# A change to a kernel

A Trainium2 kernel in raw Bass. Each change is traced through the code before it is run; then its result is given, and at the end why.

## The inputs

From the reference program:

~~~python
D_MODEL = 1024
BATCH = 1
SEQ = 1024
DEPTH = 1
DEC_BATCH = 1
DEC_SEQ = 32
PAST_LEN = 256
CHUNK = 64
Q_BLOCK = 128
N_HEADS = 8
QK_NOPE = 64
QK_ROPE = 32
V_HEAD = 64
KV_LORA = 256
Q_LORA = 768
D_ATTN = N_HEADS * V_HEAD
D_CONV = 512
CONV_W = 3
D_MIX = D_ATTN + D_CONV
D_IN_PROJ = Q_LORA + KV_LORA + QK_ROPE + 3 * D_CONV
D_FF = ((8 * D_MODEL + 3 * 256 - 1) // (3 * 256)) * 256
ROPE_THETA = 10000.0
EPS = 1e-6
SM_SCALE = (QK_NOPE + QK_ROPE) ** -0.5
kernel_name = "hybrid_mla_shortconv_streaming_step"
_drawn_inputs = setup_inputs
def setup_inputs(seed: int = 0) -> dict:
    key = jax.random.key(seed)
    ks = jax.random.split(key, 24)
    def nrm(k, shape, s):
        return jax.random.normal(k, shape, jnp.float32) * s
    return {
        "x_prompt": nrm(ks[0], (BATCH, SEQ, D_MODEL), 1.0),
        "x_sample": nrm(ks[1], (DEC_BATCH, DEC_SEQ, D_MODEL), 1.0),
        "c_prompt": nrm(ks[2], (BATCH, D_MODEL), 1.0),
        "c_sample": nrm(ks[3], (DEC_BATCH, D_MODEL), 1.0),
        "cache_kv_latent": nrm(ks[4], (DEPTH, DEC_BATCH, PAST_LEN, KV_LORA), 1.0),
        "cache_k_rope": nrm(ks[5], (DEPTH, DEC_BATCH, PAST_LEN, QK_ROPE), 1.0),
        "state_conv": nrm(ks[6], (DEPTH, DEC_BATCH, CONV_W - 1, D_CONV), 0.5),
        "w_ada": nrm(ks[7], (DEPTH, D_MODEL, 6 * D_MODEL), 0.5 * D_MODEL ** -0.5),
        "b_ada": nrm(ks[8], (DEPTH, 6 * D_MODEL), 0.02),
        "norm_mix_g": 1.0 + nrm(ks[9], (DEPTH, D_MODEL), 0.02),
        "w_in": nrm(ks[10], (DEPTH, D_MODEL, D_IN_PROJ), D_MODEL ** -0.5),
        "q_norm_g": 1.0 + nrm(ks[11], (DEPTH, Q_LORA), 0.02),
        "w_uq": nrm(ks[12], (DEPTH, Q_LORA, N_HEADS * (QK_NOPE + QK_ROPE)), Q_LORA ** -0.5),
        "kv_norm_g": 1.0 + nrm(ks[13], (DEPTH, KV_LORA), 0.02),
        "w_ukv": nrm(ks[14], (DEPTH, KV_LORA, N_HEADS * (QK_NOPE + V_HEAD)), KV_LORA ** -0.5),
        "conv_w": nrm(ks[15], (DEPTH, CONV_W, D_CONV), CONV_W ** -0.5),
        "conv_b": nrm(ks[16], (DEPTH, D_CONV), 0.02),
        "w_out": nrm(ks[17], (DEPTH, D_MIX, D_MODEL), D_MIX ** -0.5),
        "norm_ffn_g": 1.0 + nrm(ks[18], (DEPTH, D_MODEL), 0.02),
        "w_gate": nrm(ks[19], (DEPTH, D_MODEL, D_FF), D_MODEL ** -0.5),
        "w_up": nrm(ks[20], (DEPTH, D_MODEL, D_FF), D_MODEL ** -0.5),
        "w_down": nrm(ks[21], (DEPTH, D_FF, D_MODEL), D_FF ** -0.5),
        "final_norm_g": 1.0 + nrm(ks[22], (D_MODEL,), 0.02),
    }
def setup_inputs(seed=0):
    import zlib
    import numpy as np
    out = dict(_drawn_inputs(seed))
    spreads = {}
    factors = {'cache_kv_latent': 3.052,
     'cache_k_rope': 6.111,
     'state_conv': 3.357,
     'q_norm_g': 8.0,
     'w_uq': 2.837,
     'conv_b': 8.0,
     'norm_ffn_g': 8.0,
     'final_norm_g': 2.815}
    for name, (base, spread) in spreads.items():
        noise = np.random.default_rng([zlib.crc32(name.encode()), seed]).standard_normal(out[name].shape)
        drawn = base * np.exp(spread * noise) if base else spread * noise
        out[name] = __import__('jax').numpy.asarray(drawn.astype(out[name].dtype))
    for name, factor in factors.items():
        out[name] = (out[name] * factor).astype(out[name].dtype)
    return out
~~~

## The kernel

This version passes the check below. Parts that the changes do not touch are left out, as marked.

~~~python
from contextlib import ExitStack
import numpy as np
import concourse.bass as bass
from concourse import mybir
F32 = mybir.dt.float32
F32R = mybir.dt.float32r
ALU = mybir.AluOpType
ACT = mybir.ActivationFunctionType
AX_X = mybir.AxisListType.X
P = 128
D = 1024
KD = D // P
S = 1024
SD = 32
T = S + SD
NCH = 3
CH = T // NCH
PAST = 256
TK = S + PAST + SD
HEADS = 8
NOPE, ROPE, VH = 64, 32, 64
HALF = ROPE // 2
KVR, QR = 256, 768
KQ, KKV = QR // P, KVR // P
# ... lines 25 to 30 left out
EPS = 1e-6
SCALE = float(NOPE + ROPE) ** -0.5
# ... lines 33 to 39 left out
V_BADA, V_NMIX, V_QG, V_KVG, V_CW, V_CB, V_FFN, V_FIN, V_C, V_ST, V_END = (
# ... lines 41 to 47 left out
S_AOUT = S_CQ + KQ
S_FFN = S_AOUT + 4
# ... lines 50 to 55 left out
G_CKV = G_COUT + KD
# ... lines 57 to 70 stand in the diff
def unit_of(u):
    e, t = UNIT_ORDER[u]
    if t < UNITS - 1:
        return e, P * t, P, 0, P * (t + 1), [(v, P) for v in range(t + 1)]
    return e, S, SD, S, PAST + SD, [(8, P), (9, P), (10, SD)]
def build(nc, x_prompt, x_sample, c_prompt, c_sample, cache_kv_latent, cache_k_rope, state_conv,
# ... lines 77 to 80 left out
    with ctx:
        U = T * 4
        start = nc.sbuf_base
        ctx.enter_context(nc.sbuf_tensor("arena", [P, ARENA // 4], F32))
        def at(name, shape, dt, off):
            size = 4 * int(np.prod(shape[1:]))
            assert off % 32 == 0 and off + size <= ARENA, (name, off, size)
            return nc.alloc_sbuf_tensor_at(name, shape, dt, offset=ARENA0 + off)
        ARENA0 = -(-start // 32) * 32
        X = at("X", [P, KD, T], F32, 0)
# ... lines 91 to 94 left out
        COS = at("COS", [P, T], F32, o)
        SIN = at("SIN", [P, T], F32, o + U)
        PTS = at("PTS", [P, 2, KD * P], F32, o)
        IDENT = at("IDENT", [P, P], F32, o + 2 * U)
        ONES = at("ONES", [P, P], F32, o + 2 * U + 512)
        VEC = at("VEC", [P, P], F32, o + 2 * U + 1024)
        CS = at("CS", [P, KD, 2], F32, o + 2 * U + 1536)
        MOD = at("MOD", [P, 48, 2], F32, o + 2 * U + 1600)
# ... lines 103 to 106 left out
        SUM = at("SUM", [P, 2], F32, o + 2 * U + 2176)
        RCP = at("RCP", [P, 2], F32, o + 2 * U + 2208)
# ... lines 109 to 114 stand in the diff
        YH = at("YH", [P, NJ, T], F32R, B + 16 * U)
        YL = at("YL", [P, NJ, T], F32R, B + 20 * U)
        ADA0 = at("ADA0", [P, KD, 16 * P], F32, B)
        XN = at("XN", [P, KD, T], F32, B + 16 * U)
# ... lines 119 to 122 left out
        CC = at("CC", [P, T], F32, B + 24 * U + 4256)
        BB = at("BB", [P, T], F32, B + 25 * U + 4256)
# ... lines 125 to 130 stand in the diff
        o = B + 24 * U + 5248
        SQ2 = at("SQ2", [P, T], F32, o)
        SSK = at("SSK", [P, T], F32, o + U)
# ... lines 134 to 140 stand in the diff
        KT = [at(f"KT{e}", [P, TK], F32, o + 5248 * e) for e in range(2)]
        QT = [at(f"QT{e}", [P, T], F32, o + 10496 + U * e) for e in range(2)]
        o = o + 10496 + 2 * U
        V = at("V", [P, 11, P], F32, o)
        WQP = at("WQP", [P, KQ, 2, NOPE], F32, o + 5632)
        WKP = at("WKP", [P, KKV, 2, NOPE], F32, o + 8704)
        WVP = at("WVP", [P, KKV, 2, VH], F32, o + 10752)
# ... lines 148 to 150 left out
        QF = at("QF", [P, T], F32, o)
        PL = at("PL", [P, 2, KVR], F32, o + U)
        PK = at("PK", [P, 2, ROPE], F32, o + U + 2048)
# ... lines 154 to 159 stand in the diff
        SS3 = at("SS3", [P, T], F32, B + 2 * U)
        TT3 = at("TT3", [P, 2, T], F32, B + 3 * U)
        H2H = at("H2H", [P, KD, T], F32R, B + 16 * U)
        H2L = at("H2L", [P, KD, T], F32R, B + 24 * U)
        AH = at("AH", [P, 4, T], F32R, B + 5 * U)
        AL = at("AL", [P, 4, T], F32R, B + 9 * U)
# ... lines 166 to 172 stand in the diff
            return ctx.enter_context(nc.semaphore(name))
# ... lines 174 to 179 left out
        x_turned = sem("x_turned")
        x_kept_dve = sem("x_kept_dve")
        x_kept_act = sem("x_kept_act")
        cond_ready = sem("cond_ready")
        square_summed = sem("square_summed")
# ... lines 185 to 190 stand in the diff
        ada_used = sem("ada_used")
# ... lines 192 to 196 left out
        squared = sem("squared")
        summed = sem("summed")
        dev_ready = sem("dev_ready")
        rstd_ready = sem("rstd_ready")
        h_scaled = sem("h_scaled")
        h_full = sem("h_full")
        h_hi = sem("h_hi")
        h_lo = sem("h_lo")
# ... lines 205 to 209 left out
        y_lo = sem("y_lo")
# ... lines 211 to 226 stand in the diff
        rows_turned = sem("rows_turned")
# ... lines 228 to 230 left out
        q_full = sem("q_full")
        k_full = sem("k_full")
        v_full = sem("v_full")
        q_kept = sem("q_kept")
        k_kept = sem("k_kept")
        v_kept = sem("v_kept")
        rope_loaded = sem("rope_loaded")
# ... lines 238 to 251 left out
        y_ready = sem("y_ready")
        y_turned = sem("y_turned")
        y_kept_dve = sem("y_kept_dve")
        y_kept_act = sem("y_kept_act")
        states_stored = sem("states_stored")
        x_loaded = [sem(f"x_loaded{n}") for n in range(4)]
        ada0_loaded = [sem(f"ada0_loaded{n}") for n in range(4)]
        ada_loaded = [sem(f"ada_loaded{n}") for n in range(2)]
        raw_loaded = [sem(f"raw_loaded{n}") for n in range(2)]
# ... lines 261 to 267 stand in the diff
        wout = w_out[0].rearrange("(k p) m -> p k m", p=P)
# ... lines 269 to 275 left out
        def chunks(g, rows=slice(0, P)):
            b = NCH * (g % 2)
            return PS[rows, b:b + NCH, 0:CH]
        def in_chunks(ap):
            return ap.rearrange("p (n c) -> p n c", n=NCH)
# ... lines 281 to 284 left out
        def tile_of(buf, k):
            return buf[:, k, :] if isinstance(k, int) else \
                buf[:, bass.ds(k, 1), :].rearrange("p a t -> p (a t)")
        def wait_filled(eng, g, dyn=0):
            eng.wait_ge(ps_full[g % 2], dyn + (g // 2 + 1))
        def wait_kept(eng, g, dyn=0):
            eng.wait_ge(ps_free[g % 2], dyn + (g // 2 + 2))
        def wait_loaded(eng, s, dyn=0):
            eng.wait_ge(raw_loaded[s % 2], 16 * dyn + 16 * (s // 2 + 1))
        @block.sync
        def _(sp):
# ... lines 296 to 340 left out
                load_slot(S_AOUT + n, wout[:, 0:NJ, n * 2 * P:(n + 1) * 2 * P], k=NJ)
# ... lines 342 to 368 stand in the diff
            for n in range(2, 4):
# ... lines 370 to 382 left out
            for n in range(UNITS):
# ... lines 384 to 394 stand in the diff
            pe.sem_inc(q_full, 1)
            pe.sem_inc(v_full, 1)
# ... lines 397 to 409 left out
            def ada(n, bank, col, dyn=0):
                pe.wait_ge(acc_ready, 2 * dyn + (2 * n + 6))
                for m in range(2):
                    for st in range(2):
                        mm = pe.matmul(PS[:, bank, bass.ds(col + (2 * m + st), 1)], ACC[:, st, m * P:(m + 1) * P],
                                       ONES[:, 0:1], start=True, stop=True)
                mm.then_inc(ada_used, 1)
            def begin_slot(s, dyn=0):
# ... lines 418 to 436 stand in the diff
                return [{n: w[:, n, m * P:(m + 1) * P] for n in range(k)} for w in hi_lo(s, k)]
            def total(g, ss, tiles_summed):
                pe.wait_ge(summed, tiles_summed)
                begin_group(g)
                for n in range(NCH):
# ... lines 442 to 447 stand in the diff
                for n in range(UNITS):
                    r = P if n < KD else SD
                    mm = pe.matmul(PS[:, NCH * (g % 2) + n // 4, (n % 4) * P:(n % 4) * P + r],
# ... lines 451 to 457 stand in the diff
                    pe.wait_ge(x_kept_dve, UNITS)
# ... lines 459 to 466 stand in the diff
                for n in range(6):
                    begin_slot(n, 3 * i)
# ... lines 469 to 487 left out
            with pe.Fori(0, KQ // 2) as i:
                for n in range(2):
# ... lines 490 to 496 stand in the diff
                    pe.transpose(PS[:, 6, (2 * f + n) * P:(2 * f + n + 1) * P], PL[:, n, f * P:(f + 1) * P], IDENT[:])
                for q in range(2):
# ... lines 499 to 515 stand in the diff
                for k in range(KQ):
                    for n in range(NCH):
# ... lines 518 to 525 stand in the diff
            pe.wait_ge(past_kept, 3)
            for n in range(UNITS):
                r = P if n < KD else SD
                col = n * P if n < KD else S + PAST
                if n >= 2:
                    pe.wait_ge(rows_kept, n - 1)
                for f in range(KKV):
                    pe.transpose(PS[0:r, 6 + n % 2, f * P:(f + 1) * P], LAT[:, f, col:col + r], IDENT[:])
                pe.transpose(PS[0:r, 6 + n % 2, KVR:KVR + 48], KR[0:48, col:col + r], IDENT[0:48, 0:48])\
# ... lines 535 to 540 stand in the diff
                pe.wait_ge(o_kept, PAIR_UNITS * j + 1)
                for n in range(4):
                    for k in range(KKV):
                        mm = pe.matmul(PS[:, 3 + n, 0:TK // 4], WKP[:, k].rearrange("p e d -> p (e d)"),
# ... lines 545 to 603 left out
            with pe.Fori(0, 2) as i:
                for n in range(2):
                    begin_slot(S_AOUT + n, i)
                    for m in range(2):
# ... lines 608 to 621 stand in the diff
                    begin_slot(s + n, dyn_s)
# ... lines 623 to 646 stand in the diff
                wait_loaded(act, s, dyn)
                wait_filled(act, g, dyn_g)
                act.activation(WH[:, s % 2, :], RAW[:, s % 2, :], ACT.Copy).then_inc(w_hi, 1)
# ... lines 650 to 678 left out
            for k in range(KD):
                act.wait_ge(h_scaled, k + 1)
                for st, t in ((0, slice(0, S)), (1, slice(S, T))):
# ... lines 682 to 687 stand in the diff
            def modulate(tt, hh, a, shift, n):
                for k in range(KD):
                    act.wait_ge(h_scaled, KD * n + k + 1)
# ... lines 691 to 717 left out
            for n in range(KQ):
                split_hi(S_CQ + n + 1, G_CQ + n - 1)
                keep(G_CQ + n, CQ[:, n, :])
# ... lines 721 to 727 stand in the diff
                act.activation(WQR[:, :, q], WQ[:].rearrange("p k (h c) -> p k h c", h=HEADS)[:, :, :, c:c + HALF],
                               ACT.Copy).then_inc(wq_rotary, 1)
# ... lines 730 to 736 left out
            for n in range(UNITS):
# ... lines 738 to 741 left out
                act.activation(LO[r, n % 2, :], PS[r, 6 + n % 2, 0:KVR], ACT.Copy)
                act.activation(KO[r, n % 2, :].rearrange("p (q d) -> p q d", q=2),
# ... lines 744 to 753 stand in the diff
                    if u >= 2:
                        act.wait_ge(p_turned, PAIR_UNITS * j + (u - 1))
                    src = PS[0:nq, 2 * (u % 2):2 * (u % 2) + 2, :].rearrange("p b k -> p (b k)")[:, 0:nk]
# ... lines 757 to 776 left out
            for m in range(KD):
                if m % 2 == 0:
                    split_hi(S_AOUT + m // 2 + 1, G_AOUT + m - 1)
# ... lines 780 to 791 stand in the diff
                        act.activation(in_chunks(SG[:, n // 2, :]), chunks(g + n), ACT.Silu)\
                            .then_inc(ps_free[(g + n) % 2], 1)
# ... lines 794 to 801 left out
            split_hi(S_LAST + 1, G_LAST - 1)
            for m in range(KD):
# ... lines 804 to 816 stand in the diff
            dve.sem_inc(y_full, 1)
            dve.sem_inc(y_lo, 1)
            dve.sem_inc(a_full, 2)
            dve.sem_inc(o_kept, 1)
            dve.sem_inc(exp_done, 1)
            dve.sem_inc(pt_kept, 1)
            for n in range(2):
# ... lines 824 to 829 stand in the diff
            for n in range(UNITS):
                r = P if n < KD else SD
                dve.wait_ge(x_turned, n + 1)
# ... lines 833 to 835 left out
            def add_square(ss, sq, sums, done=0):
                dve.wait_ge(squared, sums)
                dve.wait_ge(summed, done)
                dve.tensor_tensor(ss[:], ss[:], sq, ALU.add).then_inc(summed, 1)
            dve.wait_ge(square_summed, UNITS)
# ... lines 841 to 846 stand in the diff
                    .then_inc(ps_free[g % 2], 1)
            def invert(ss, n):
                dve.wait_ge(dev_ready, n + 1)
                dve.reciprocal(ss[:], ss[:]).then_inc(rstd_ready, 1)
                dve.wait_ge(rstd_ready, n + 1)
# ... lines 852 to 857 left out
            def scales(a, sc, gain):
                for st in range(2):
# ... lines 860 to 865 stand in the diff
            for k in range(KD):
                dve.tensor_tensor(XN[:, k, :], X[:, k, :], PS[:, 0:NCH, :].rearrange("p n c -> p (n c)")[:, 0:T],
# ... lines 868 to 873 stand in the diff
            dve.wait_ge(scales_ready, 2)
            def split_lo(s, dyn=0):
                dve.wait_ge(w_hi, 2 * dyn + (s + 1))
                dve.tensor_tensor(WL[:, s % 2, :], RAW[:, s % 2, :], WH[:, s % 2, :].bitcast(F32), ALU.subtract)\
                    .then_inc(w_lo, 1)
            split_lo(0)
            def normed(tt, ss, hh, hl, n):
                def rest(k):
                    dve.wait_ge(h_hi, KD * n + k + 1)
                    dve.tensor_tensor(hl[:, k, :], tt[:, k % 2, :], hh[:, k, :].bitcast(F32), ALU.subtract)\
                        .then_inc(h_lo, 1)
# ... lines 885 to 891 stand in the diff
            for k in range(KD):
# ... lines 893 to 898 left out
                dve.tensor_tensor(HL[:, k, :], XN[:, k, :], HH[:, k, :].bitcast(F32), ALU.subtract).then_inc(h_lo, 1)
            dve.wait_ge(h_lo, KD)
# ... lines 901 to 916 stand in the diff
                    split_lo(n + 1, 3 * i)
# ... lines 918 to 996 left out
            for rows, op in ((lo, ALU.subtract), (up, ALU.add)):
                for t, off in ((slice(0, S), 0), (slice(S, T), PAST)):
                    k = KR[rows, t.start + off:t.stop + off]
                    dve.tensor_tensor(k, k, TR[rows, t], op).then_inc(k_rope_step, 1)
            variance(SSK, G_NKV, KVR)
# ... lines 1002 to 1039 stand in the diff
            for e, rows in ((0, (64, 96)), (1, (0, 32))):
                for q in range(2):
# ... lines 1042 to 1047 stand in the diff
                    dve.tensor_copy(KT[e][rows, :].rearrange("p (n c) -> p n c", n=4), PS[rows, 3:7, 0:TK // 4])\
# ... lines 1049 to 1095 left out
            with dve.Fori(0, 2) as i:
                for n in range(2):
                    split_lo(S_AOUT + n + 1, i)
                    for m in range(2):
                        add_gated(G_AOUT + 2 * n + m, G1, 4 * i + (2 * n + m), 2 * i)
# ... lines 1101 to 1112 stand in the diff
                        wait_kept(dve, g + n - 1, dyn_g)
                        wait_filled(dve, g + n, dyn_g)
# ... lines 1115 to 1134 left out
            for m in range(KD):
                add_gated(G_LAST + m, G2, m)
# ... lines 1137 to 1160 stand in the diff
                    h = 2 * j + e
                    ins = pool.tensor_copy(WQP[:, :, e, :], WQ[:, :, bass.ds(h * (NOPE + ROPE), NOPE)])
# ... lines 1163 to 1201 left out
~~~

## The check

Each version is built for the chip and then run in the instruction-level simulator with its race detector on. The run must end, and the outputs must be finite and agree with the reference within bounds. A version can fail by a data race, a semaphore race, a deadlock, NaN or inf, wrong values, a read of memory that it has not written, or a refusal by the build. The simulator fills memory that was never written with NaN and refuses most reads of bytes that still belong to an earlier tile.

## Change 1, to the kernel above

~~~diff
--- before.py
+++ after.py
@@ -57,14 +57,14 @@
 G_KR = G_CKV + KKV
 G_NKV = G_KR + 1
 G_CQ = G_NKV + 1
-G_NQ = G_CQ + KQ
-G_X1 = G_NQ + 1
-G_AOUT = G_X1 + 2
+G_XA = G_CQ + KQ
+G_NQ = G_XA + 1
+G_XB = G_NQ + 1
+G_AOUT = G_XB + 1
 G_N2 = G_AOUT + KD
 G_FFN = G_N2 + 1
 G_LOOP = G_FFN + 4
 G_LAST = G_LOOP + 12 * (NG - 1)
-G_FIN = G_LAST + 8
 UNITS = 9
 PAIR_UNITS = 2 * UNITS
 UNIT_ORDER = [it for n in range(UNITS) for it in ((0, (UNITS - 1 - n) % UNITS), (1, (n - 1) % UNITS))]
@@ -109,6 +109,7 @@
         ST = at("ST", [P, NJ, 2 * (CW - 1)], F32, o + 2 * U + 2240)
         MS = at("MS", [P, UNITS + 7], F32, o + 2 * U + 2304)
         RT = at("RT", [P, UNITS + 7], F32, o + 2 * U + 2368)
+        ZERO = RT[:, UNITS + 6:UNITS + 7]
         B = o + 2 * U + 2432
         HH = at("HH", [P, KD, T], F32R, B)
         HL = at("HL", [P, KD, T], F32R, B + 8 * U)
@@ -125,6 +126,7 @@
         GG = at("GG", [P, T + 4], F32, B + 26 * U + 4256)
         ADA = at("ADA", [P, 2, KD, 2 * P], F32, B + 28 * U + 4256)
         ACC = at("ACC", [P, 2, 2 * P], F32, B + 28 * U + 4256 + 16384)
+        ACC0 = at("ACC0", [P, 2, 2, 4 * P], F32, B + 24 * U)
         CQ = at("CQ", [P, KQ, T], F32, B + 16 * U)
         CKV = at("CKV", [P, KKV, T], F32, B + 22 * U)
         KR = at("KR", [P, TK], F32, B + 24 * U)
@@ -134,7 +136,6 @@
         SSQ = at("SSQ", [P, T], F32, o + 2 * U)
         TR = at("TR", [P, T], F32, o + 3 * U)
         WQ = at("WQ", [P, KQ, QR], F32, o + 4 * U)
-        QROT = at("QROT", [P, 2, T], F32, B)
         WKV = at("WKV", [P, KKV, HEADS * (NOPE + VH)], F32, B)
         LAT = at("LAT", [P, KKV, TK], F32, B + 2 * U)
         o = B + 2 * U + 10496
@@ -154,6 +155,8 @@
         LO = at("LO", [P, 2, KVR], F32, o + U + 2304)
         KO = at("KO", [P, 2, ROPE], F32, o + U + 4352)
         WQR = at("WQR", [P, KQ, 2, HEADS, HALF], F32, o + U + 4608)
+        QROT = at("QROT", [P, 2, T], F32, B + 22 * U)
+        RSQ = at("RSQ", [P, T], F32, B + 28 * U + 1024)
         PP = at("PP", [P, 2, D], F32, B + 22 * U)
         AOL = at("AOL", [P, NJ, T], F32R, B + 24 * U)
         SQ3 = at("SQ3", [P, 2, T], F32, B)
@@ -166,7 +169,7 @@
         SG = at("SG", [P, 2, T], F32, B + 13 * U)
         SQ4 = at("SQ4", [P, 2, T], F32, B + 16 * U)
         SS4 = at("SS4", [P, T], F32, B + 18 * U)
-        ORW = at("ORW", [P, 2, D], F32, B + 19 * U)
+        ORW = at("ORW", [P, 4, D], F32, B + 19 * U)
         PS = ctx.enter_context(nc.psum_tensor("PS", [P, 8, 512], F32))
         rope_dram = nc.dram_tensor("q_rope_rows", [2, P, T], F32, kind="Internal").ap()
         def sem(name):
@@ -185,6 +188,8 @@
         tok_var = sem("tok_var")
         tok_dev = sem("tok_dev")
         tok_rstd = sem("tok_rstd")
+        totals_ready = sem("totals_ready")
+        acc0_ready = sem("acc0_ready")
         ada0_used = sem("ada0_used")
         acc_step = sem("acc_step")
         acc_ready = sem("acc_ready")
@@ -211,16 +216,17 @@
         states_kept = sem("states_kept")
         k_rope_step = sem("k_rope_step")
         lat_ready = sem("lat_ready")
-        q_ready = sem("q_ready")
         wq_loaded = sem("wq_loaded")
         wkv_loaded = sem("wkv_loaded")
         past_loaded = sem("past_loaded")
         past_turned = sem("past_turned")
         past_kept = sem("past_kept")
         zeroed = sem("zeroed")
+        wq_scaled = sem("wq_scaled")
         wq_rotary = sem("wq_rotary")
         pool_zeroed = sem("pool_zeroed")
         mask_loaded = sem("mask_loaded")
+        q_part = sem("q_part")
         q_rope_step = sem("q_rope_step")
         rope_stored = sem("rope_stored")
         k_rope_copied = sem("k_rope_copied")
@@ -261,7 +267,7 @@
         ps_full = [sem(f"ps_full{n}") for n in range(2)]
         ps_free = [sem(f"ps_free{n}") for n in range(2)]
         rows_stored = [sem(f"rows_stored{n}") for n in range(2)]
-        y_stored = [sem(f"y_stored{n}") for n in range(2)]
+        y_stored = [sem(f"y_stored{n}") for n in range(4)]
         block = ctx.enter_context(nc.Block())
         win = w_in[0].rearrange("(k p) m -> p k m", p=P)
         wada = w_ada[0].rearrange("(k p) m -> p k m", p=P)
@@ -342,27 +348,27 @@
             wait_filled(sp, G_CQ + KQ - 1)
             sp.dma_start(PL[:], cache_kv_latent[0, 0].rearrange("(n p) m -> p n m", p=P)).then_inc(past_loaded, 16)
             sp.dma_start(PK[:], cache_k_rope[0, 0].rearrange("(n p) m -> p n m", p=P)).then_inc(past_loaded, 16)
+            sp.dma_start(WKV[:], w_ukv[0].rearrange("(k p) m -> p k m", p=P)).then_inc(wkv_loaded, 16)
             sp.wait_ge(pool_zeroed, 4)
             for e, row in ((0, 80), (1, 16)):
                 sp.dma_start(QT[e][row:row + KD, :], c_qmask).then_inc(mask_loaded, 16)
                 sp.dma_start(KT[e][row:row + KD, :], c_kmask).then_inc(mask_loaded, 16)
+            sp.wait_ge(q_rope_step, 6)
+            for q in range(2):
+                sp.dma_start(rope_dram[q], QROT[:, q]).then_inc(rope_stored, 16)
+            sp.wait_ge(rope_stored, 32)
+            def load_rope(first_row):
+                for e, rows in ((0, (64, 96)), (1, (0, 32))):
+                    for q in range(2):
+                        sp.dma_start(QT[e][rows[q]:rows[q] + HALF, :],
+                                     rope_dram[q, bass.ds(first_row + HALF * e, HALF), :]).then_inc(rope_loaded, 16)
+            load_rope(0)
             for n in range(UNITS):
                 sp.wait_ge(rows_kept, n + 1)
                 r, dst, kdst = (slice(0, P), lat_p, kr_p) if n < KD else (slice(0, SD), lat_s, kr_s)
                 t = slice(n * P, (n + 1) * P) if n < KD else slice(0, SD)
                 sp.dma_start(dst[0, 0, t, :], LO[r, n % 2]).then_inc(rows_stored[n % 2], 16)
                 sp.dma_start(kdst[0, 0, t, :], KO[r, n % 2]).then_inc(rows_stored[n % 2], 16)
-            sp.wait_ge(q_rope_step, 4)
-            for q in range(2):
-                sp.dma_start(rope_dram[q], QROT[:, q]).then_inc(rope_stored, 16)
-            sp.wait_ge(rope_stored, 32)
-            sp.dma_start(WKV[:], w_ukv[0].rearrange("(k p) m -> p k m", p=P)).then_inc(wkv_loaded, 16)
-            def load_rope(first_row):
-                for e, rows in ((0, (64, 96)), (1, (0, 32))):
-                    for q in range(2):
-                        sp.dma_start(QT[e][rows[q]:rows[q] + HALF, :],
-                                     rope_dram[q, bass.ds(first_row + HALF * e, HALF), :]).then_inc(rope_loaded, 16)
-            load_rope(0)
             with sp.Fori(1, NJ) as j:
                 sp.wait_ge(s_full, PAIR_UNITS * j)
                 load_rope(2 * HALF * j)
@@ -384,11 +390,12 @@
                 sp.wait_ge(y_kept_dve, n + 1)
                 sp.wait_ge(y_kept_act, n + 1)
                 dst = y_prompt[0, n * P:(n + 1) * P, :] if n < KD else y_sample[0]
-                sp.dma_start(dst, ORW[0:P if n < KD else SD, n % 2]).then_inc(y_stored[n % 2], 16)
+                sp.dma_start(dst, ORW[0:P if n < KD else SD, n % 4]).then_inc(y_stored[n % 4], 16)
             sp.wait_ge(states_stored, 16 * 2 * NJ)
             for n in range(2):
                 sp.wait_ge(rows_stored[n], 32 * (5 - n))
-                sp.wait_ge(y_stored[n], 16 * (5 - n))
+            for n in range(4):
+                sp.wait_ge(y_stored[n], 16 * len(range(n, UNITS, 4)))
         @block.tensor
         def _(pe):
             pe.sem_inc(ada_used, 1)
@@ -418,19 +425,21 @@
                 pe.wait_ge(w_lo, 2 * dyn + (s + 3))
             def begin_group(g, dyn=0):
                 pe.wait_ge(ps_free[g % 2], dyn + (g // 2 + 1))
+            def step(g, weights, moving, k, first, last):
+                b = NCH * (g % 2)
+                for w, xs in ((weights[0][k], moving), (weights[1][k], moving[:1])):
+                    for n in range(NCH):
+                        for x in xs:
+                            mm = pe.matmul(PS[:, b + n, 0:CH], w, x[k][:, n * CH:(n + 1) * CH],
+                                           start=(first and w is weights[0][k] and x is xs[0]),
+                                           stop=(last and w is weights[1][k]))
+                if last:
+                    mm.then_inc(ps_full[g % 2], 1)
             def product(g, weights, moving, ks, before=None):
-                b = NCH * (g % 2)
                 for k in ks:
                     if before:
                         before(k)
-                    for w, xs in ((weights[0][k], moving), (weights[1][k], moving[:1])):
-                        for n in range(NCH):
-                            for x in xs:
-                                mm = pe.matmul(PS[:, b + n, 0:CH], w, x[k][:, n * CH:(n + 1) * CH],
-                                               start=(k == 0 and w is weights[0][k] and x is xs[0]),
-                                               stop=(k == ks[-1] and w is weights[1][k]))
-                mm.then_inc(ps_full[g % 2], 1)
-                return mm
+                    step(g, weights, moving, k, k == 0, k == ks[-1])
             def cut(pair, first=0):
                 return [{k: buf[:, first + k, :] for k in range(buf.shape[1] - first)} for buf in pair]
             def weights_of(s, k=KD, m=0):
@@ -442,6 +451,13 @@
                     mm = pe.matmul(PS[:, NCH * (g % 2) + n, 0:CH], ONES[:], ss[:, n * CH:(n + 1) * CH],
                                    start=True, stop=True)
                 mm.then_inc(ps_full[g % 2], 1)
+            def token_totals(bank, col, ss, tiles_summed):
+                pe.wait_ge(summed, tiles_summed)
+                for n in range(UNITS):
+                    r = P if n < KD else SD
+                    mm = pe.matmul(PS[0:r, bank, col + n:col + n + 1], ss[:, n * P:n * P + r], ONES[:, 0:1],
+                                   start=True, stop=True)
+                mm.then_inc(totals_ready, 1)
             def spread(g, norm):
                 pe.wait_ge(tok_rstd, norm)
                 begin_group(g)
@@ -451,7 +467,7 @@
                                    RT[0:r, n:n + 1].broadcast_to([r, P]), IDENT[0:r, 0:r], start=True, stop=True)
                 mm.then_inc(ps_full[g % 2], 1)
             pe.wait_ge(cond_ready, 1)
-            for m in range(16):
+            for m in (0, 1, 2, 3, 8, 9, 10, 11):
                 if m % 4 == 0:
                     pe.wait_ge(ada0_loaded[m // 4], 16)
                 if m == 2:
@@ -459,8 +475,15 @@
                     pe.wait_ge(x_kept_act, UNITS)
                     spread(G_N1, 1)
                 for k in range(KD):
-                    mm = pe.matmul(PS[:, 6, 2 * m:2 * m + 2], ADA0[:, k, m * P:(m + 1) * P], CS[:, k, :],
-                                   start=(k == 0), stop=(k == KD - 1))
+                    pe.matmul(PS[:, 6, 2 * m:2 * m + 2], ADA0[:, k, m * P:(m + 1) * P], CS[:, k, :],
+                              start=(k == 0), stop=(k == KD - 1))
+            for c in range(2):
+                pe.wait_ge(acc0_ready, 2 * c + 2)
+                for m in range(4):
+                    for st in range(2):
+                        col = 2 * (4 * (2 * c + 1) + m) + st
+                        mm = pe.matmul(PS[:, 6, col:col + 1], ACC0[:, c, st, m * P:(m + 1) * P], ONES[:, 0:1],
+                                       start=True, stop=True)
             mm.then_inc(ada0_used, 1)
             h = cut((HH, HL))
             with pe.Fori(0, 2) as i:
@@ -490,7 +513,19 @@
                     begin_slot(S_CQ + n, i)
                     begin_group(G_CQ + n, i)
                     product(G_CQ + n, weights_of(S_CQ + n), h, range(KD))
-            total(G_NQ, SSQ, 7)
+            pe.wait_ge(wq_rotary, 2)
+            for q, g in enumerate((G_XA, G_XB)):
+                begin_group(g)
+                for k in range(KQ):
+                    if q == 0 and k == KQ - 1:
+                        wait_kept(pe, G_CQ + k)
+                    for n in range(NCH):
+                        mm = pe.matmul(PS[:, NCH * (g % 2) + n, 0:CH],
+                                       WQR[:, k, q].rearrange("p h c -> p (h c)"),
+                                       CQ[:, k, n * CH:(n + 1) * CH], start=(k == 0), stop=(k == KQ - 1))
+                mm.then_inc(ps_full[g % 2], 1)
+                if q == 0:
+                    total(G_NQ, SSQ, 7)
             pe.wait_ge(past_loaded, 32)
             for n in range(2):
                 for f in range(KKV):
@@ -499,17 +534,6 @@
                     mm = pe.transpose(PS[0:HALF, 7, (2 * q + n) * P:(2 * q + n + 1) * P],
                                       PK[:, n, q * HALF:(q + 1) * HALF], IDENT[:])
             mm.then_inc(past_turned, 1)
-            pe.wait_ge(wq_rotary, 2)
-            for q in range(2):
-                begin_group(G_X1 + q)
-                for k in range(KQ):
-                    if q == 0:
-                        pe.wait_ge(q_ready, k + 1)
-                    for n in range(NCH):
-                        mm = pe.matmul(PS[:, NCH * ((G_X1 + q) % 2) + n, 0:CH],
-                                       WQR[:, k, q].rearrange("p h c -> p (h c)"),
-                                       CQ[:, k, n * CH:(n + 1) * CH], start=(k == 0), stop=(k == KQ - 1))
-                mm.then_inc(ps_full[(G_X1 + q) % 2], 1)
             def query_product(j):
                 pe.wait_ge(wqp_ready, j + 1)
                 pe.wait_ge(exp_done, PAIR_UNITS * j + 1)
@@ -518,8 +542,7 @@
                         mm = pe.matmul(PS[:, n, 0:CH], WQP[:, k].rearrange("p e d -> p (e d)"),
                                        CQ[:, k, n * CH:(n + 1) * CH], start=(k == 0), stop=(k == KQ - 1))
                 mm.then_inc(q_full, 1)
-            begin_group(G_X1 + 2)
-            begin_group(G_X1 + 3)
+            begin_group(G_NQ + 2)
             query_product(0)
             pe.wait_ge(lat_ready, 4)
             pe.wait_ge(k_rope_step, 4)
@@ -535,6 +558,7 @@
                     .then_inc(rows_turned, 1)
             pe.wait_ge(rows_kept, UNITS)
             pe.wait_ge(mask_loaded, 64)
+            begin_group(G_XB + 2)
             def pair(j, more):
                 pe.wait_ge(wkvp_ready, j + 1)
                 pe.wait_ge(pt_kept, PAIR_UNITS * j + 1)
@@ -608,14 +632,16 @@
                         g = G_AOUT + 2 * n + m
                         begin_group(g, 2 * i)
                         product(g, weights_of(S_AOUT + n, NJ, m), ao, range(NJ))
-            total(G_N2, SS3, 15)
+            token_totals(7, 0, SS3, 15)
+            spread(G_N2, 2)
             h2 = cut((H2H, H2L))
             def gate_up(s, g, dyn_s=0, dyn_g=0, first=False):
                 for n in range(4):
+                    if first and n < 2:
+                        continue
                     begin_slot(s + n, dyn_s)
                     begin_group(g + n, dyn_g)
-                    product(g + n, weights_of(s + n), h2, range(KD),
-                            before=(lambda k: pe.wait_ge(h_lo, KD + k + 1)) if first and n == 0 else None)
+                    product(g + n, weights_of(s + n), h2, range(KD))
             def down(s, g, a0, tiles_ready, dyn_s=0, dyn_g=0):
                 pe.wait_ge(a_full, tiles_ready)
                 for n in range(2):
@@ -623,24 +649,36 @@
                     for m in range(4):
                         begin_group(g + 4 * n + m, dyn_g)
                         product(g + 4 * n + m, weights_of(s + n, 2, m), cut((AH, AL), a0), range(2))
+            for n in range(2):
+                begin_slot(S_FFN + n)
+            for k in range(KD):
+                pe.wait_ge(h_lo, KD + k + 1)
+                for n in range(2):
+                    if k == 0:
+                        begin_group(G_FFN + n)
+                    step(G_FFN + n, weights_of(S_FFN + n), h2, k, k == 0, k == KD - 1)
             gate_up(S_FFN, G_FFN, first=True)
             with pe.Fori(0, (NG - 1) // 2) as i:
                 for n in range(2):
                     gate_up(S_LOOP + 6 * n, G_LOOP + 12 * n, 6 * i, 12 * i)
                     down(S_LOOP + 6 * n + 4, G_LOOP + 12 * n + 4, 2 * n, 4 * i + (2 * n + 4), 6 * i, 12 * i)
             down(S_LAST, G_LAST, 0, 2 * NG + 2)
-            total(G_FIN, SS4, 23)
             for n in range(UNITS):
                 r = P if n < KD else SD
-                if n == 0:
-                    pe.wait_ge(y_ready, KD)
-                if n >= 2:
-                    pe.wait_ge(y_kept_dve, n - 1)
-                    pe.wait_ge(y_kept_act, n - 1)
+                if n >= 3:
+                    pe.wait_ge(y_kept_dve, n - 2)
+                    pe.wait_ge(y_kept_act, n - 2)
                 for k in range(KD):
-                    mm = pe.transpose(PS[0:r, 2 * (n % 2) + k // 4, (k % 4) * P:(k % 4 + 1) * P],
+                    if n == 0:
+                        if k == 0:
+                            begin_group(G_LAST + 8)
+                            begin_group(G_LAST + 9)
+                        pe.wait_ge(y_ready, k + 1)
+                    mm = pe.transpose(PS[0:r, 2 * (n % 3) + k // 4, (k % 4) * P:(k % 4 + 1) * P],
                                       X[:, k, n * P:n * P + r], IDENT[:])
                 mm.then_inc(y_turned, 1)
+                if n == 0:
+                    token_totals(7, 0, SS4, 23)
         @block.scalar
         def _(act):
             def split_hi(s, g, dyn=0, dyn_g=0):
@@ -682,6 +720,9 @@
                     ins = act.activation(HH[:, k, t], XN[:, k, t], ACT.Identity,
                                          bias=MOD[:, SH1 + k, st:st + 1], scale=A1[:, st, k:k + 1])
                 ins.then_inc(h_hi, 1)
+            def token_root(norm):
+                act.wait_ge(tok_var, norm)
+                act.activation(MS[:, 0:UNITS], MS[:, 0:UNITS], ACT.Sqrt).then_inc(tok_dev, 1)
             def root(ss, g):
                 wait_kept(act, g)
                 act.activation(ss[:], ss[:], ACT.Sqrt).then_inc(dev_ready, 1)
@@ -721,7 +762,7 @@
                 wait_kept(act, G_CQ + n)
                 act.wait_ge(summed, n + 1)
                 act.activation(SQ2[:], CQ[:, n, :], ACT.Square).then_inc(squared, 1)
-            act.wait_ge(wq_loaded, 16)
+            act.wait_ge(wq_scaled, KQ)
             wait_filled(act, G_CQ + KQ - 1)
             for q in range(2):
                 c = NOPE + q * HALF
@@ -744,10 +785,6 @@
                                PS[r, 6 + n % 2, KVR:KVR + 64].rearrange("p (q d) -> p q d", q=2)[:, :, 0:HALF],
                                ACT.Copy).then_inc(rows_kept, 1)
             with act.Fori(0, NJ) as j:
-                act.wait_ge(q_full, j + 2)
-                for e in range(2):
-                    rows = slice(NOPE * e, NOPE * (e + 1))
-                    act.activation(in_chunks(QT[e][rows, :]), PS[rows, 0:NCH, 0:CH], ACT.Copy).then_inc(q_kept, 1)
                 def exponentials(u):
                     e, q0, nq, k0, nk, tiles = unit_of(u)
                     act.wait_ge(nm_ready, PAIR_UNITS * j + (u + 1))
@@ -780,12 +817,14 @@
                 wait_kept(act, G_AOUT + m)
                 act.wait_ge(summed, m + 7)
                 act.activation(SQ3[:, 0, :], X[:, m, :], ACT.Square).then_inc(squared, 1)
-            root(SS3, G_N2)
+            token_root(2)
+            split_hi(S_FFN + 1, G_AOUT + KD - 1)
             act.wait_ge(scales_ready, 4)
             modulate(TT3, H2H, A2, SH2, 1)
             def gate_up(s, g, tile, dyn_s=0, dyn_g=0, dyn_t=0):
                 for n in range(4):
-                    split_hi(s + n + 1, g + n - 1, dyn_s, dyn_g)
+                    if (s, n) != (S_FFN, 0):
+                        split_hi(s + n + 1, g + n - 1, dyn_s, dyn_g)
                     if n % 2 == 0:
                         act.wait_ge(a_full, dyn_t + (tile + n // 2 + 1))
                         wait_filled(act, g + n, dyn_g)
@@ -804,13 +843,18 @@
                 wait_kept(act, G_LAST + m)
                 act.wait_ge(summed, 15 + m)
                 act.activation(SQ4[:, 0, :], X[:, m, :], ACT.Square).then_inc(squared, 1)
-            root(SS4, G_FIN)
+                act.wait_ge(squared, 17 + m)
+                act.activation(X[:, m, :], X[:, m, :], ACT.Identity, bias=ZERO, scale=VEC[:, V_FIN + m:V_FIN + m + 1])\
+                    .then_inc(y_ready, 1)
+            token_root(3)
+            act.wait_ge(tok_rstd, 3)
             for n in range(UNITS):
                 r = P if n < KD else SD
                 act.wait_ge(y_turned, n + 1)
-                if n >= 2:
-                    act.wait_ge(y_stored[n % 2], 16 * (n // 2))
-                act.activation(ORW[0:r, n % 2, 512:D], PS[0:r, 2 * (n % 2) + 1, :], ACT.Copy).then_inc(y_kept_act, 1)
+                if n >= 4:
+                    act.wait_ge(y_stored[n % 4], 16 * (n // 4))
+                act.activation(ORW[0:r, n % 4, 512:D], PS[0:r, 2 * (n % 3) + 1, :], ACT.Identity, bias=ZERO[0:r],
+                               scale=RT[0:r, n:n + 1]).then_inc(y_kept_act, 1)
         @block.vector
         def _(dve):
             dve.sem_inc(w_lo, 2)
@@ -824,6 +868,7 @@
                 dve.sem_inc(ps_free[n], 1)
             dve.sem_inc(acc_ready, 4)
             dve.memset(ONES[:], 1.0)
+            dve.memset(ZERO, 0.0)
             dve.memset(MS[:], 1.0).then_inc(ones_set, 1)
             dve.wait_ge(vec_full, 1)
             dve.tensor_copy(VEC[:, 0:V_END], PS[:, 7, 0:V_END]).then_inc(vec_ready, 1)
@@ -841,6 +886,13 @@
             dve.tensor_scalar(MS[:, 0:UNITS], MS[:, 0:UNITS], 1.0 / D, EPS, ALU.mult, ALU.add).then_inc(tok_var, 1)
             dve.wait_ge(tok_dev, 1)
             dve.reciprocal(RT[:, 0:UNITS], MS[:, 0:UNITS]).then_inc(tok_rstd, 1)
+            def token_rstd(norm):
+                dve.wait_ge(totals_ready, norm - 1)
+                dve.tensor_scalar(MS[:, 0:KD], PS[:, 7, 0:KD], 1.0 / D, EPS, ALU.mult, ALU.add)
+                dve.tensor_scalar(MS[0:SD, KD:UNITS], PS[0:SD, 7, KD:UNITS], 1.0 / D, EPS, ALU.mult, ALU.add)\
+                    .then_inc(tok_var, 1)
+                dve.wait_ge(tok_dev, norm)
+                dve.reciprocal(RT[:, 0:UNITS], MS[:, 0:UNITS]).then_inc(tok_rstd, 1)
             def variance(ss, g, width):
                 wait_filled(dve, g)
                 dve.tensor_scalar(in_chunks(ss[:]), chunks(g), 1.0 / width, EPS, ALU.mult, ALU.add)\
@@ -860,6 +912,22 @@
                     dve.scalar_tensor_tensor(a[:, st, :], MOD[:, sc:sc + KD, st], 1.0, VEC[:, gain:gain + KD],
                                              ALU.add, ALU.mult).then_inc(scales_ready, 1)
             dve.wait_ge(vec_ready, 1)
+            def weighted_sum(dst, src, steps, ready):
+                for k in range(KD):
+                    for st in range(2):
+                        if k == 0:
+                            ins = dve.tensor_scalar(dst[:, st, :], src[:, k, :], CS[:, k, st:st + 1], None, ALU.mult)
+                        else:
+                            dve.wait_ge(acc_step, steps + (2 * k - 1 + st))
+                            ins = dve.scalar_tensor_tensor(dst[:, st, :], src[:, k, :], CS[:, k, st:st + 1],
+                                                           dst[:, st, :], ALU.mult, ALU.add)
+                        ins.then_inc(acc_step if k < KD - 1 else ready, 1)
+            def accumulate_first(c):
+                dve.wait_ge(ada0_loaded[2 * c + 1], 16)
+                weighted_sum(ACC0[:, c], ADA0[:, :, (2 * c + 1) * 4 * P:(2 * c + 2) * 4 * P], 14 * c, acc0_ready)
+            dve.wait_ge(cond_ready, 1)
+            dve.wait_ge(x_turned, UNITS)
+            accumulate_first(0)
             wait_filled(dve, G_N1)
             dve.wait_ge(x_kept_dve, UNITS)
             dve.wait_ge(x_kept_act, UNITS)
@@ -868,6 +936,7 @@
                                   ALU.mult).then_inc(h_scaled, 1)
             dve.wait_ge(h_scaled, KD)
             dve.sem_inc(ps_free[G_N1 % 2], 1)
+            accumulate_first(1)
             dve.wait_ge(ada0_used, 1)
             add_bias(6, 0, 16, 1)
             scales(A1, SC1, V_NMIX)
@@ -885,7 +954,7 @@
                 for k in range(KD):
                     if k >= 2:
                         dve.wait_ge(h_lo, KD * n + k - 1)
-                    dve.tensor_tensor(tt[:, k % 2, :], X[:, k, :], ss[:], ALU.mult).then_inc(h_scaled, 1)
+                    dve.tensor_tensor(tt[:, k % 2, :], X[:, k, :], ss, ALU.mult).then_inc(h_scaled, 1)
                     if k >= 1:
                         rest(k - 1)
                 rest(KD - 1)
@@ -901,16 +970,7 @@
             def accumulate(n, dyn=0):
                 dve.wait_ge(ada_loaded[n % 2], 8 * dyn + 16 * (n // 2 + 1))
                 dve.wait_ge(ada_used, dyn + (n + 1))
-                for k in range(KD):
-                    for st in range(2):
-                        w = ADA[:, n % 2, k, :]
-                        if k == 0:
-                            ins = dve.tensor_scalar(ACC[:, st, :], w, CS[:, k, st:st + 1], None, ALU.mult)
-                        else:
-                            dve.wait_ge(acc_step, 14 * dyn + (14 * n + 2 * k - 1 + st))
-                            ins = dve.scalar_tensor_tensor(ACC[:, st, :], w, CS[:, k, st:st + 1], ACC[:, st, :],
-                                                           ALU.mult, ALU.add)
-                        ins.then_inc(acc_step if k < KD - 1 else acc_ready, 1)
+                weighted_sum(ACC, ADA[:, n % 2], 14 * dyn + (14 * n + 28), acc_ready)
             dve.memset(GG[:, 0:CW - 1], 0.0).then_inc(pads_set, 1)
             with dve.Fori(0, 2) as i:
                 for n in range(6):
@@ -1002,38 +1062,42 @@
             with dve.Fori(0, KQ // 2) as i:
                 for n in range(2):
                     split_lo(S_CQ + n + 1, i)
+                    dve.wait_ge(wq_loaded, 16)
+                    dve.tensor_scalar(tile_of(WQ, 2 * i + n), tile_of(WQ, 2 * i + n),
+                                      VEC[:, bass.ds(2 * i + (V_QG + n), 1)], None, ALU.mult).then_inc(wq_scaled, 1)
                     dve.wait_ge(squared, 2 * i + (n + 3))
                     dve.wait_ge(summed, 2 * i + (n + 1))
                     dve.tensor_tensor(SSQ[:], SSQ[:], SQ2[:], ALU.add).then_inc(summed, 1)
             invert(SSK, 0)
-            variance(SSQ, G_NQ, QR)
+            wait_filled(dve, G_CQ + KQ - 1)
             for f in range(KKV):
                 for t, off in ((slice(0, S), 0), (slice(S, T), PAST)):
                     dve.scalar_tensor_tensor(LAT[:, f, t.start + off:t.stop + off], CKV[:, f, t],
                                              VEC[:, V_KVG + f:V_KVG + f + 1], SSK[:, t], ALU.mult, ALU.mult)\
                         .then_inc(lat_ready, 1)
-            invert(SSQ, 1)
-            for k in range(KQ):
-                dve.scalar_tensor_tensor(CQ[:, k, :], CQ[:, k, :], VEC[:, V_QG + k:V_QG + k + 1], SSQ[:],
-                                         ALU.mult, ALU.mult).then_inc(q_ready, 1)
-            g = G_X1
-            for q in range(2):
-                wait_filled(dve, g + q)
-            for n, (t1, t2, op) in enumerate(((COS, SIN, ALU.subtract), (SIN, COS, ALU.add))):
-                if n == 1:
-                    dve.wait_ge(q_rope_step, 3)
-                a = dve.tensor_tensor(in_chunks(QROT[:, n, :]), chunks(g), in_chunks(t1[:]), ALU.mult)
-                b = dve.tensor_tensor(in_chunks(QF[:]), chunks(g + 1), in_chunks(t2[:]), ALU.mult)
-                if n == 0:
-                    a.then_inc(q_rope_step, 1)
-                    b.then_inc(q_rope_step, 1)
-                    dve.wait_ge(q_rope_step, 2)
-                else:
-                    a.then_inc(ps_free[g % 2], 1)
-                    b.then_inc(ps_free[(g + 1) % 2], 1)
-                    wait_kept(dve, g)
-                    wait_kept(dve, g + 1)
-                dve.tensor_tensor(QROT[:, n, :], QROT[:, n, :], QF[:], op).then_inc(q_rope_step, 1)
+            dve.wait_ge(lat_ready, 4)
+            wait_filled(dve, G_XA)
+            dve.tensor_tensor(in_chunks(QROT[:, 0, :]), chunks(G_XA), in_chunks(COS[:]), ALU.mult)
+            dve.tensor_tensor(in_chunks(QROT[:, 1, :]), chunks(G_XA), in_chunks(SIN[:]), ALU.mult)\
+                .then_inc(ps_free[G_XA % 2], 1)
+            variance(SSQ, G_NQ, QR)
+            dve.wait_ge(dev_ready, 2)
+            dve.reciprocal(RSQ[:], SSQ[:]).then_inc(rstd_ready, 1)
+            dve.wait_ge(rstd_ready, 2)
+            wait_kept(dve, G_XA)
+            for buf in (QROT[:, 0, :], QROT[:, 1, :], SIN[:], COS[:]):
+                dve.tensor_tensor(buf, buf, RSQ[:], ALU.mult).then_inc(q_rope_step, 1)
+            wait_filled(dve, G_XB)
+            dve.wait_ge(q_rope_step, 4)
+            ins = dve.tensor_tensor(in_chunks(QF[:]), chunks(G_XB), in_chunks(SIN[:]), ALU.mult)
+            ins.then_inc(q_part, 1)
+            dve.wait_ge(q_part, 1)
+            dve.tensor_tensor(QROT[:, 0, :], QROT[:, 0, :], QF[:], ALU.subtract).then_inc(q_rope_step, 1)
+            dve.wait_ge(q_rope_step, 5)
+            dve.tensor_tensor(in_chunks(QF[:]), chunks(G_XB), in_chunks(COS[:]), ALU.mult)\
+                .then_inc(ps_free[G_XB % 2], 1)
+            wait_kept(dve, G_XB)
+            dve.tensor_tensor(QROT[:, 1, :], QROT[:, 1, :], QF[:], ALU.add).then_inc(q_rope_step, 1)
             dve.wait_ge(k_rope_step, 4)
             dve.wait_ge(past_kept, 3)
             dve.wait_ge(pool_zeroed, 4)
@@ -1042,6 +1106,11 @@
                     dve.tensor_copy(KT[e][rows[q]:rows[q] + HALF, :], KR[32 * q:32 * q + HALF, :])\
                         .then_inc(k_rope_copied, 1)
             with dve.Fori(0, NJ) as j:
+                dve.wait_ge(q_full, j + 2)
+                for e in range(2):
+                    rows = slice(NOPE * e, NOPE * (e + 1))
+                    dve.tensor_tensor(in_chunks(QT[e][rows, :]), PS[rows, 0:NCH, 0:CH], in_chunks(RSQ[rows, :]), ALU.mult)\
+                        .then_inc(q_kept, 1)
                 dve.wait_ge(k_full, j + 1)
                 for e in range(2):
                     rows = slice(NOPE * e, NOPE * (e + 1))
@@ -1101,12 +1170,16 @@
                         dve.wait_ge(squared, 4 * i + (2 * n + m + 9))
                         dve.wait_ge(summed, 4 * i + (2 * n + m + 7))
                         dve.tensor_tensor(SS3[:], SS3[:], SQ3[:, 0, :], ALU.add).then_inc(summed, 1)
-            variance(SS3, G_N2, D)
-            invert(SS3, 2)
-            normed(TT3, SS3, H2H, H2L, 1)
+            split_lo(S_FFN + 1)
+            token_rstd(2)
+            wait_filled(dve, G_N2)
+            normed(TT3, PS[:, 0:NCH, :].rearrange("p n c -> p (n c)")[:, 0:T] if G_N2 % 2 == 0 else
+                   PS[:, NCH:2 * NCH, :].rearrange("p n c -> p (n c)")[:, 0:T], H2H, H2L, 1)
+            dve.sem_inc(ps_free[G_N2 % 2], 1)
             def gate_up(s, g, tile, a0, dyn_s=0, dyn_g=0, dyn_t=0):
                 for n in range(4):
-                    split_lo(s + n + 1, dyn_s)
+                    if (s, n) != (S_FFN, 0):
+                        split_lo(s + n + 1, dyn_s)
                     if n % 2 == 1:
                         t = n // 2
                         count = dyn_t + (tile + t + 1)
@@ -1137,24 +1210,22 @@
                 if m >= 1:
                     add_square(SS4, SQ4[:, 0, :], 16 + m, 14 + m)
             add_square(SS4, SQ4[:, 0, :], 16 + KD, 14 + KD)
-            variance(SS4, G_FIN, D)
-            invert(SS4, 3)
-            for k in range(KD):
-                dve.scalar_tensor_tensor(X[:, k, :], X[:, k, :], VEC[:, V_FIN + k:V_FIN + k + 1], SS4[:],
-                                         ALU.mult, ALU.mult).then_inc(y_ready, 1)
+            token_rstd(3)
+            dve.wait_ge(tok_rstd, 3)
             for n in range(UNITS):
                 r = P if n < KD else SD
                 dve.wait_ge(y_turned, n + 1)
-                if n >= 2:
-                    dve.wait_ge(y_stored[n % 2], 16 * (n // 2))
-                dve.tensor_copy(ORW[0:r, n % 2, 0:512], PS[0:r, 2 * (n % 2), :]).then_inc(y_kept_dve, 1)
+                if n >= 4:
+                    dve.wait_ge(y_stored[n % 4], 16 * (n // 4))
+                dve.tensor_scalar(ORW[0:r, n % 4, 0:512], PS[0:r, 2 * (n % 3), :], RT[0:r, n:n + 1], None, ALU.mult)\
+                    .then_inc(y_kept_dve, 1)
         @block.gpsimd
         def _(pool):
             wait_filled(pool, G_CQ + KQ - 1)
             for e in range(2):
                 pool.memset(QT[e][:], 0.0).then_inc(pool_zeroed, 1)
                 pool.memset(KT[e][:], 0.0).then_inc(pool_zeroed, 1)
-            pool.wait_ge(wq_loaded, 16)
+            pool.wait_ge(wq_scaled, KQ)
             with pool.Fori(0, NJ) as j:
                 pool.wait_ge(q_full, j + 1)
                 for e in range(2):
~~~

### Trace

1. Inventory, in diff order.
 - Constants: X groups become G_XA, G_NQ, G_XB; G_FIN goes.
 - Buffers: ZERO (RT column 15), ACC0 at B+24U, QROT at B+22U, RSQ at B+28U+1024, four-slot ORW.
 - Semaphores: totals_ready, acc0_ready, wq_scaled, q_part, four y_stored; q_ready goes.
 - SP: WKV and rope traffic move before the row stores; output stores use four slots.
 - PE: product splits into step; token_totals (bank 7) is added; half of ADA0 goes through ACC0; XA, NQ, XB are reordered; G_N2 becomes a spread; FFN groups 0 and 1 interleave; the output uses banks 0-5.
 - ACT: token_root, a wait on wq_scaled, QT copies removed, split_hi(S_FFN+1) hoisted, final gain written into X, scaled output.
 - DVE: token_rstd, weighted_sum, accumulate_first, WQ scaling, q rotation, QT scaling, split_lo(S_FFN+1) hoisted, scaled output.
 - Pool: waits on wq_scaled.

2. Do the ACC0 counts hold? For c=0, k=0 makes acc_step 2; k=1 waits for 1 and 2; k=7 waits for 13 and 14 and raises acc0_ready to 2. For c=1 the base is 14 and acc0_ready reaches 4. PE waits for 2, then 4. Later accumulation starts from 28, matching two first sums of 14. PE columns for c=0 are 8-15 and for c=1 are 24-31, exactly the tiles its m list skips. DVE waits for `x_turned` 9 before writing ACC0; the names declared in the omitted lines near B+24U cannot be checked. ADA0 is not reused before `ada0_used`, which follows acc0_ready 4.

3. Does RSQ trample a live buffer? With U = 4224, B+28U+1024 equals B+27U+5248, which is TR's address, and it ends at B+28U+5248 where WQ begins. TR's last use is the key rotation earlier on DVE. AOL ends at B+28U. QROT covers CKV's two tiles, and `dve.wait_ge(lat_ready, 4)` follows the last CKV reads. This place holds.

4. Is the query rotation right? QROT0 = XA·COS, QROT1 = XA·SIN, then both, with SIN and COS, are multiplied by RSQ (q_rope_step 4). QF = XB·SIN is subtracted (5), then QF = XB·COS is added (6). SP waits for 6. The gain is in WQ before WQR and WQP are made, through wq_scaled 6. QT gets RSQ from DVE, one PSUM and one SBUF input at the same rows, after pool_zeroed 4. The printed arithmetic agrees. Where SP issues the WQ load, against DVE's now earlier wq_loaded wait, is left out.

5. Are group counts kept? Three groups still lie between CQ and AOUT, each with one ps_free increment: the QROT1 product, variance, and the second QF product. XA and XB share a parity, and XB's begin_group waits for XA kept. The query product takes banks 0-2 after `begin_group(G_NQ + 2)`; the absolute parity of G_NQ rests on omitted constants. Banks 3-6 are guarded by `begin_group(G_XB + 2)`.

6. Moving rope traffic before row stores: can ACT stall on LO? ACT may wait for rows_stored at n=2, but SP needs only q_rope_step 6, whose PE groups XA, NQ and XB precede the row transposes. The root of SSQ is in omitted lines; no printed line after the row loop contains it. No cycle shows here.

7. At the second norm, what does ACT do after the last AOUT square? `token_root(2)` comes first. It starts with `act.wait_ge(tok_var, norm)`, so it needs tok_var 2. Only afterwards comes `split_hi(S_FFN + 1, G_AOUT + KD - 1)`, whose activation on WH increments w_hi.

8. What raises tok_var to 2? The first norm's tensor_scalar gives 1. The only other increments are inside token_rstd, and the second stands in `token_rstd(2)` on DVE. Before that call DVE executes `split_lo(S_FFN + 1)`, which begins with `dve.wait_ge(w_hi, 2 * dyn + (s + 1))`, so it needs w_hi S_FFN+2.

9. Could w_hi already be S_FFN+2? S_FFN = S_AOUT+4. ACT's AOUT loop calls split_hi at m = 0, 2, 4, 6 for slots S_AOUT+1 to S_AOUT+4. The last is S_FFN, leaving w_hi at S_FFN+1. DVE's AOUT loop ends with split_lo(S_AOUT+4), which needs precisely S_FFN+1 and passes. A standing surplus would break split_lo(0), which needs w_hi 1 as proof that slot 0's WH was written. The missing increment is therefore ACT's split_hi(S_FFN+1), held behind the tok_var wait.

10. The cycle is ACT at tok_var ≥ 2 with value 1, and DVE at w_hi ≥ S_FFN+2 with value S_FFN+1. Neither queue can skip its wait: the Trainium skill's PSUM page says ScalarE and VectorE queues are strict FIFO. PE finishes token_totals(7, 0, SS3, 15), making totals_ready 1, then stops in `spread(G_N2, 2)` at tok_rstd 2. SP cannot supply either count. In the old code DVE ran variance and invert before split_lo, so it fed ACT's root first.

11. Remaining places, briefly. Bank 7 gets disjoint columns; `token_rstd` rewrites MS column 8 on rows 0-31 only, and elsewhere it stays positive. G_N2's ps_free increment follows the h_hi 16 wait, hence all PSUM reads. ORW takes 16384 bytes from B+19U, ending under B+24U. Slot reuse waits 16·(n//4), and the last waits are 48, 32, 32, 32. PE reuses banks at n=3 after one y_kept on each side. ACT rescales X[:, m] only after its own square, squared 17+m.

12. Ranking: no fault is established before the second norm, and the omitted WQ load point would, if bad, also stop the run. The ACT/DVE cycle occurs on every schedule and blocks every output. The forecast is a deadlock between attention's output projection and the feed-forward part.

Verdict before the run: it deadlocks (chance of passing: 3 in 100).

### Result

The version deadlocked.

~~~text
DeadlockException: Deadlock detected!
simulate(): machine quiescent with 18 timeline(s) still parked — deadlock:
  core 0 I-3092: parked on SemWait { wait: SyncWait { sync_type: semaphore, id: 113, ant_name: Some("tok_rstd"), wait_mode: sem_ge_imm, wait_value: Some(2), wait_reg: None }, receive_overhead_ns: 12 }
  core 0 I-462: parked on SemWait { wait: SyncWait { sync_type: semaphore, id: 123, ant_name: Some("w_lo"), wait_mode: sem_ge_imm, wait_value: Some(33), wait_reg: None }, receive_overhead_ns: 0 }
  core 0 I-5118: parked on SemWait { wait: SyncWait { sync_type: semaphore, id: 111, ant_name: Some("tok_var"), wait_mode: sem_ge_imm, wait_value: Some(2), wait_reg: None }, receive_overhead_ns: 8 }
  core 0 I-7175: parked on SemWait { wait: SyncWait { sync_type: semaphore, id: 122, ant_name: Some("w_hi"), wait_mode: sem_ge_imm, wait_value: Some(31), wait_reg: None }, receive_overhead_ns: 7 }
[cut]
~~~

## Trying a fix

Steps 7 to 10 found it: ACT's `tok_var` 2 and DVE's `w_hi` 31 wait on each other, leaving PE at `tok_rstd` 2. `w_lo` 33 is likely SP's; the message is cut. ACT must split before `token_root(2)`, which keeps both hoisted splits.

~~~diff
--- before.py
+++ after.py
@@ -818,6 +818,6 @@
                 act.wait_ge(summed, m + 7)
                 act.activation(SQ3[:, 0, :], X[:, m, :], ACT.Square).then_inc(squared, 1)
+            split_hi(S_FFN + 1, G_AOUT + KD - 1)
             token_root(2)
-            split_hi(S_FFN + 1, G_AOUT + KD - 1)
             act.wait_ge(scales_ready, 4)
             modulate(TT3, H2H, A2, SH2, 1)
~~~

ACT's split needs only its loaded slot and the last AOUT group, both independent of the norm. It raises `w_hi` to 31, so DVE passes `split_lo`, enters `token_rstd(2)` and feeds ACT's root. No count changes. The danger is a fault behind the stop: the shared statistics in `MS` and `RT`, the interleaved FFN groups, or the reordered output. The printed counts for these agree, so a pass is likely. Chance of passing: 85 in 100.

The patched version passed the check.

The run confirms that the moved `split_hi` ends the deadlock and that no second fault shows; the patched version was not run on a chip. The patch cures the fault and keeps both hoists, giving up only ACT's root before its split. "ACT must split before `token_root(2)`" is false: moving DVE's `split_lo(S_FFN + 1)` below `token_rstd(2)` would also break the cycle. Naming SP for `w_lo` 33 guesses at left-out lines.

## Why change 1 failed

The rule is the code's own: each engine runs its printed stream in order, and the PSUM page of the Trainium skill calls the ScalarE and VectorE queues strict FIFO. A chip would hang as well (not run). Before the change, ACT also took its root first, but DVE had run `variance(SS3, G_N2, D)` and `invert(SS3, 2)` before its next split, so the wait orders of the two engines agreed.

The trace in hindsight. The forecast was right, by the real cause. Steps 7 to 9 decided it, and they hold.

Step 6 is false in "SP needs only q_rope_step 6": SP also passes `pool_zeroed` 4 and `rope_stored` 32 before the row stores. Neither depends on the row stores.

Step 5 is false in "Banks 3-6 are guarded by `begin_group(G_XB + 2)`": a group takes three banks, so that wait covers banks 3-5 at most. Bank 6, which the row transposes use, is guarded by `pe.wait_ge(rows_kept, UNITS)`.

Step 12 is false in "blocks every output": SP issues the stores to `lat_p`, `lat_s`, `kr_p` and `kr_s` before the attention loop, ahead of the cycle. The cycle blocks `y_prompt` and `y_sample` and keeps the run from ending.

The names near B+24U (step 2), the WQ load point (steps 4 and 12), the SSQ root (step 6) and the parity of G_NQ (step 5) rested on left-out lines. The patched version, which differs from the failing one only in the moved line, settles for the simulator that these stop nothing and give no wrong values there.

To carry over. When work is hoisted on two engines that feed each other, write the order of each engine's waits and increments at the hoisted point, and check that each wait's increment does not stand behind the other engine's blocked wait.
